# A change to a kernel

A Trainium2 kernel in raw Bass. Each change is traced through the code before it is run; then its result is given, and at the end why.

## The inputs

From the reference program:

~~~python
D_MODEL = 2048
BATCH = 1
SEQ = 256
DEPTH = 1
CTX_LEN = 256
GRID_W = 64
N_DIR = 2
MIX_WIDTH = D_MODEL
GLA_HEADS = 4
GLA_WIDTH = MIX_WIDTH // 2
GLA_DV = GLA_WIDTH // GLA_HEADS
GLA_DK = GLA_DV // 2
GLA_LR = 16
GLA_NORMALIZER = 16.0
MLSTM_HEADS = 4
MLSTM_WIDTH = MIX_WIDTH - GLA_WIDTH
MLSTM_DV = MLSTM_WIDTH // MLSTM_HEADS
MLSTM_DK = MLSTM_DV // 2
CHUNK = 64
D_FF = 128 * ((8 * D_MODEL // 3 + 127) // 128)
CONV_K = 3
EPS = 1e-6
PROJ_SIZES = (GLA_HEADS * GLA_DK, GLA_HEADS * GLA_DK, GLA_WIDTH, GLA_WIDTH, GLA_LR,
              MLSTM_HEADS * MLSTM_DK, MLSTM_HEADS * MLSTM_DK, MLSTM_WIDTH, MLSTM_WIDTH,
              N_DIR * 2 * MLSTM_HEADS)
PROJ_WIDTH = sum(PROJ_SIZES)
PROJ_SPLITS = tuple(int(s) for s in np.cumsum(PROJ_SIZES)[:-1])
DEPTH_2 = 2
PLE_DIM = 256
POOL_EXPAND = 2
E_POOL = POOL_EXPAND * D_MODEL
POOL_WINDOWS = (2, 4, 8, 16)
N_POOL_GROUPS = len(POOL_WINDOWS)
G_POOL = E_POOL // N_POOL_GROUPS
N_HEADS = D_MODEL // 128
V_DIM = 128
def setup_inputs(seed=0):
    out = dict(first_inputs(seed))
    for name, value in second_inputs(seed + 1).items():
        if name != "x":
            out[name + "_2"] = value
    return out
def setup_inputs(seed=0):
    import zlib
    import numpy as np
    out = dict(_drawn_inputs(seed))
    spreads = {}
    factors = {'mlstm_g_norm': 3.092,
     'conv_b': 8.0,
     'post_norm_2': 2.855,
     'pool_scale_2': 3.519,
     'mla_q_norm_2': 6.518,
     'mla_kv_norm_2': 4.033,
     'ple_norm_2': 23.098}
    for name, (base, spread) in spreads.items():
        noise = np.random.default_rng([zlib.crc32(name.encode()), seed]).standard_normal(out[name].shape)
        drawn = base * np.exp(spread * noise) if base else spread * noise
        out[name] = __import__('jax').numpy.asarray(drawn.astype(out[name].dtype))
    for name, factor in factors.items():
        out[name] = (out[name] * factor).astype(out[name].dtype)
    return out
~~~

## The kernel

This version passes the check below. Parts that the changes do not touch are left out, as marked.

~~~python
from contextlib import ExitStack
import numpy as np
import concourse.bass as bass
from concourse import mybir
F32 = mybir.dt.float32
F32R = mybir.dt.float32r
I32 = mybir.dt.int32
I8 = mybir.dt.int8
ALU = mybir.AluOpType
ACT = mybir.ActivationFunctionType
AX = mybir.AxisListType.X
P = 128
D = 2048
KD = D // P
T = 256
HEADS = 4
DK, DV = 128, 256
FF = 5504
KF = FF // P
EPS = 1e-6
# ... lines 21 to 25 left out
SM_SCALE = (128 + 64) ** -0.5
LEVELS = (128, 64, 32, 16, 8, 4, 2, 1)
BLOCKS = 16
SLOT = BLOCKS * P
RING, PAIR = 4, 2
ROUNDS = (8, 2, 7, 7)
# ... lines 32 to 39 stand in the diff
BASE, COUNT, EVAC = {}, {}, {}
_s = _e = 0
for _n, _c, _v in PHASES:
    BASE[_n], COUNT[_n], EVAC[_n] = _s, _c, _e
    _s, _e = _s + _c, _e + _v
STEPS_IN_ALL = _s
MOD_AT = BASE["mix_out"] + 2
STORED, _s = {}, 0
for _n, _c in [("lr", 1), ("key", 8), ("value", 16), ("query", 8), ("gate", 16), ("mix_out", 16), ("up", 2 * KF), ("down", KF),
# ... lines 49 to 53 left out
def place(name, n):
    w = STORED[name] + n
    return w + (EARLY if w < MOD_AT else MSLOTS)
# ... lines 57 to 59 left out
for _n, _c in [("c2", 2 * KD), ("b_mod", 96), ("g1", 16), ("g2", 16), ("gfin", 16), ("conv_w", 9 * KF),
               ("conv_b", KF), ("lr_b", 8), ("gla_g", 2), ("ml_g", 2), ("pre0", 16), ("pre1", 16),
               ("post0", 16), ("post1", 16), ("pscale", 32), ("ple0", 16), ("ple1", 16),
               ("q_norm", 4), ("kv_norm", 4), ("gate_b", 2), ("eps", 1), ("invf", 1), ("halfpi", 1),
               ("corr", 64)]:
    VEC[_n] = _w
    _w += _c
NVEC = _w
KB = 1024
# ... lines 69 to 84 stand in the diff
class Steps:
    def __init__(self, eng, sem, base=0):
        self.eng, self.sem, self.base, self.n = eng, sem, base, 0
    def start(self):
        self.eng.wait_ge(self.sem, self.base)
    def done(self, ins):
        ins.then_inc(self.sem, 1)
        self.n += 1
    def wait(self):
        if self.n:
            self.eng.wait_ge(self.sem, self.base + self.n)
def turns(eng, n, tail=0, lead=0):
    q = max((n - tail) // RING, 0)
    if q > lead + 1:
        for j in range(RING * lead):
            yield j // RING, j % RING
        with eng.Fori(lead, q) as i:
            for r in range(RING):
                yield i, r
    else:
        q = 0
    for j in range(RING * q, n):
        yield j // RING, j % RING
def build(nc, A, out):
    with ExitStack() as ctx:
        sems = {}
        def sem(name):
            if name not in sems:
                sems[name] = ctx.enter_context(nc.semaphore(name))
            return sems[name]
        arena0 = (nc.sbuf_base + 63) // 64 * 64
        ctx.enter_context(nc.sbuf_tensor("arena", [P, (nc.sbuf_usable_end - arena0 - 64) // 4], F32))
        def at(name, cols, kb, dt=F32, rows=P):
            return nc.alloc_sbuf_tensor_at(name, [rows, cols], dt, offset=arena0 + int(kb * KB))
        RAW = [at(f"raw{i}", SLOT, 8 * i) for i in range(RING)]
# ... lines 120 to 122 left out
        mods = at("mods", 192, 67.5)
        eye = at("eye", P, 68.25)
        ones = at("ones", P, 68.75)
        ssq = at("ssq", T, 69.25)
        rs = at("rs", T, 70.25)
# ... lines 128 to 130 left out
        wk = lambda name, cols, kb, dt=F32, rows=P: at(name, cols, W0 + kb, dt, rows)
# ... lines 132 to 178 left out
        R = wk("R", KD * T, 134)
        tmpx = wk("tmpx", T, 118)
        tn = wk("tn", KD * T, 118)
        x2h, x2l = wk("x2h", KD * T, 86, F32R), wk("x2l", KD * T, 102, F32R)
        hh, hl = wk("hh", KF * T, 0, F32R), wk("hl", KF * T, 43, F32R)
# ... lines 184 to 188 left out
        UPW = 16 + T
        xph, xpl = wk("xph", KD * T, 96, F32R), wk("xpl", KD * T, 112, F32R)
# ... lines 191 to 193 left out
        up = [wk("up0", UPW, 128), wk("up1", UPW, 129.0625)]
        ws = [wk("ws0", UPW, 130.125), wk("ws1", UPW, 131.1875)]
        pf = wk("pf", T, 132.25)
        gt = [wk("gt0", 2 * T, 128), wk("gt1", 2 * T, 130)]
        O = wk("O", KD * T, 0)
        ot = wk("ot", KD * T, 16)
        pj0 = wk("pj0", KD * T, 32)
# ... lines 201 to 207 stand in the diff
        kpr = wk("kpr", 2 * T, 24)
        kp = wk("kp", 2 * T, 26)
        cs = wk("cs", 2 * T, 28)
        sg2 = wk("sg2", 16 * T, 32)
        lath, latl = wk("lath", 8 * T, 48, F32R), wk("latl", 8 * T, 56, F32R)
        ssqk = wk("ssqk", T, 30)
# ... lines 214 to 235 left out
        PS = [ctx.enter_context(nc.psum_tensor(f"ps{i}", [P, 512], F32)) for i in range(8)]
        raw_loaded = [sem(f"raw_loaded{i}") for i in range(RING)]
        hi_ready, lo_ready = sem("hi_ready"), sem("lo_ready")
        mod_used = sem("mod_used")
        slot_used = sem("slot_used")
        evacuated = sem("evacuated")
        def v(name, j=0, n=1):
            return vec[:, bass.ds(VEC[name] + j, n)] if not isinstance(j, int) else \
                vec[:, VEC[name] + j:VEC[name] + j + n]
        def blk(t, j, n=1):
            return t[:, bass.ds(j * T, n * T)] if not isinstance(j, int) else t[:, j * T:(j + n) * T]
# ... lines 247 to 255 left out
        def _(sp):
            n = 0
            def freed(u=None, step=None):
                if u is not None:
                    sp.wait_ge(mod_used, u + 1)
                else:
                    sp.wait_ge(lo_ready, 2 * step + 2)
            def load_mod(u):
                nonlocal n
                if u >= RING:
                    if u >= EARLY + RING or u < EARLY:
                        freed(u=u - RING)
                    else:
                        freed(step=MOD_AT - RING + (u - EARLY))
                sp.dma_start(RAW[n % RING][:, :], A["weights"][u if u < EARLY else MOD_AT + u]).then_inc(raw_loaded[n % RING], 16)
                n += 1
            def load_step(step):
                nonlocal n
                if step < RING:
                    freed(u=EARLY - RING + step)
                elif MOD_AT <= step < MOD_AT + RING:
                    freed(u=MSLOTS - RING + (step - MOD_AT))
                else:
# ... lines 279 to 285 stand in the diff
            for step in range(MOD_AT):
                load_step(step)
            for u in range(EARLY, MSLOTS):
                load_mod(u)
            for step in range(MOD_AT, STEPS_IN_ALL):
                load_step(step)
            sp.wait_ge(sem("gate1_used"), 1 + KD)
            sp.dma_start(out, R[:, :]).then_inc(sem("stored"), 16)
            sp.wait_ge(sem("stored"), 16)
        @block.scalar
        def _(act):
            def split(phase, i, r, ahead=2):
                t = where(phase, i, r) + ahead
                if isinstance(t, int) and t >= STEPS_IN_ALL:
                    return
                p = BASE[phase] + r + ahead
                if isinstance(i, int):
                    p += RING * i
                    i = 0
                act.wait_ge(raw_loaded[p % RING], 16 * (i + p // RING + 1 + loads_before(p) // RING))
                if not isinstance(t, int) or t >= 2:
                    act.wait_ge(slot_used, t - 1)
                for h in range(2):
                    c = slice(h * SLOT // 2, (h + 1) * SLOT // 2)
                    act.activation(HI[p % PAIR][:, c], RAW[p % RING][:, c], ACT.Copy).then_inc(hi_ready, 1)
            def round_hi(name, dst, src, quads=4, order=lambda q: q):
                for n in range(quads):
# ... lines 313 to 321 stand in the diff
                    if hi:
                        for b in range(4 * q, 4 * q + 4):
                            ins = act.activation(blk(hi, b), blk(src, b), ACT.Copy, scale=v(gain, b))
                        ins.then_inc(sem("operand_hi"), 1)
                    act.activation(blk(dst, 4 * q, 4), blk(src, 4 * q, 4), ACT.Square).then_inc(sem("squares_ready"), 1)
            def mod_rows(n):
                act.wait_ge(mod_used, MSTART[n + 1])
                act.activation(mrows[n][:, :], PS[7][0:16, :], ACT.Copy).then_inc(sem("mod_rows"), 1)
            act.dma_start(vec[:, :], A["vec"]).then_inc(sem("vec_loaded"), 16)
            act.dma_start(eye[:, :], A["eye"]).then_inc(sem("eye_loaded"), 16)
            act.dma_start(xf[:, :], A["xt"]).then_inc(sem("x_loaded"), 16)
            for dst, name in ((lvl_words, "lvl"), (rep_sel, "rep_sel"), (sel_if, "sel_if"), (w_lr, "w_lr")):
                act.dma_start(dst[:, :], A[name]).then_inc(sem("tables_loaded"), 16)
# ... lines 335 to 337 left out
            for s in range(2):
                act.activation(sq[s][:, :], blk(xf, KD * s, KD), ACT.Square).then_inc(sem("squares_ready"), 1)
            root("n1", rsx[:, :], PS[2][:, :], D)
# ... lines 341 to 346 left out
            act.wait_ge(slot_used, BASE["lr"] + 1)
            act.activation(zlr[:, :], PS[0][:, :], ACT.Copy).then_inc(evacuated, 1)
            kview = K[:, :].rearrange("p (s b t) -> p s b t", s=2, b=8)
            for half, scale in ((0, 1.0), (1, DK ** -0.5)):
                for r in range(4):
                    b = 4 * half + r
                    split("key", half, r)
                    act.wait_ge(slot_used, BASE["key"] + b + 1)
                    act.activation(kview[:, :, b, :], PS[b % 2][:, :].rearrange("p (s t) -> p s t", s=2),
                                   ACT.Copy, scale=scale).then_inc(evacuated, 1)
            with act.Fori(0, 2) as i:
                for r in range(8):
                    split("value", 2 * i, r)
                    if r % 4 == 3:
                        act.wait_ge(slot_used, BASE["value"] + 8 * i + r + 1)
                        for tt in range(4):
                            act.activation(V[:, bass.ds(i * 1024 + (tt * 2048 + (r // 4) * 512), 512)],
                                           PS[4 * (r // 4) + tt][:, :], ACT.Copy).then_inc(evacuated, 1)
# ... lines 365 to 403 left out
            for g in range(2):
                act.wait_ge(sem("gla_sum"), g + 1)
                act.activation(rgrp[:, g * 512:(g + 1) * 512], PS[4 + g][:, :], ACT.Sqrt, bias=v("eps"),
                               scale=1.0 / DV).then_inc(sem("gla_root"), 1)
# ... lines 408 to 426 left out
            for n in range(9):
                h, d = n // 2, n % 2
                if n < 8:
# ... lines 430 to 432 left out
                    for t in range(2, 4):
                        c = t * 64 + 32 * d + h
                        act.activation(W[:, t * T:(t + 1) * T], blk(neg_g, 4 * d + h), ACT.Exp,
                                       bias=gtok[:, c:c + 1]).then_inc(sem("w_ctx"), 1)
                    act.wait_ge(sem("w_arg"), n + 1)
                    act.activation(W[:, 0:2 * T], W[:, 0:2 * T], ACT.Exp).then_inc(sem("w_x"), 1)
                if n >= 2 and d == 0:
                    act.wait_ge(sem("ml_h"), h)
                    act.activation(tmpo[:, :], blk(omix, 2 * h - 2, 2), ACT.Square).then_inc(sem("ml_sq"), 1)
                    act.wait_ge(sem("ml_sum"), h)
                    act.activation(rden[(h - 1) % 2][:, :], PS[7][:, 0:T], ACT.Sqrt, bias=v("eps"),
                                   scale=1.0 / DV).then_inc(sem("ml_root"), 1)
# ... lines 445 to 450 left out
            def ff_silu(j, b):
                act.wait_ge(sem("conv"), 9 * j + 9)
                act.activation(sil[b][:, :], acc[b][:, :], ACT.Silu, bias=v("conv_b", j)).then_inc(sem("ff_silu"), 1)
            def ff_hi(j, b):
                act.wait_ge(sem("ff_made"), j + 1)
                act.activation(blk(hh, j), ht[b][:, :], ACT.Copy).then_inc(sem("ff_hi"), 1)
            for i, r in turns(act, 2 * KF, lead=1):
                split("up", i, r)
                j, b = 2 * i + r // 2, r // 2
                first = isinstance(i, int) and i == 0 and r < 2
                if r % 2 == 0:
# ... lines 462 to 465 left out
                    act.wait_ge(slot_used, where("up", i, r) + 1)
                    if not isinstance(i, int) or i:
                        act.wait_ge(sem("ff_silu"), j - 1)
                    act.activation(pad[b][:, :].rearrange("p (y x) -> p y x", x=66)[:, 1:1 + GRID_H, 1:1 + GRID_W],
                                   PS[r][:, 0:T].rearrange("p (y x) -> p y x", x=GRID_W), ACT.Copy).then_inc(sem("pad_ready"), 1)
                    act.activation(acc[b][:, :], PS[r][:, 0:T], ACT.Copy, scale=v("conv_w", 9 * j + 4)).then_inc(sem("gate_used"), 1)
                elif not first:
# ... lines 473 to 484 stand in the diff
                    u = 2 * i + r // 2
                    if r % 2:
                        act.wait_ge(sem("pool_made"), u + 1)
                        act.activation(blk(ph, u), pf[:, :], ACT.Copy).then_inc(sem("pool_hi"), 1)
                        act.wait_ge(evacuated, EVAC["pool_in"] + (4 * i + (r + 1)))
                        act.activation(blk(sg, u), blk(sg, u), ACT.Silu).then_inc(sem("sg_ready"), 1)
            for i, r in turns(act, 16):
                split("group", i, r)
                s = 4 * i + r
                act.wait_ge(evacuated, EVAC["group"] + s + 1)
                act.activation(blk(y2h, 2 * s, 2), gt[r % 2][:, :], ACT.Copy).then_inc(sem("y2_hi"), 1)
            def p_operand(tag, ptr, pth):
                act.dma_start(ptr[:, :], A["pt"][:, tag * 2 * T:(tag + 1) * 2 * T]).then_inc(sem(f"p{tag}_loaded"), 16)
                act.wait_ge(sem(f"p{tag}_loaded"), 16)
                act.activation(pth[:, :], ptr[:, :], ACT.Copy).then_inc(sem(f"p{tag}_hi"), 1)
            def proj(tag, pj, s):
                split(f"proj{tag}", 0, s)
                act.wait_ge(slot_used, BASE[f"proj{tag}"] + s + 1)
                for b in range(4):
                    ins = act.activation(blk(pj, 8 * s + 2 * b, 2), PS[4 + b][:, :], ACT.Copy)
                ins.then_inc(evacuated, 1)
# ... lines 506 to 511 left out
            def gate(tag, tail=0):
                name = f"plegate{tag}"
                for i, r in turns(act, 16, tail, lead=1):
                    u = 4 * i + r
                    split(name, i, r)
                    act.wait_ge(evacuated, EVAC[name] + u + 1)
                    act.activation(sgt[r % 2][:, :], sgt[r % 2][:, :], ACT.Sigmoid).then_inc(sem(f"gate{tag}_ready"), 1)
# ... lines 519 to 522 left out
            def gated_hi(u):
                act.wait_ge(sem("gate0_used"), u + 2)
                act.activation(blk(xmh, u), blk(R, u), ACT.Copy, scale=v("pre1", u)).then_inc(sem("operand_hi"), 1)
            act.wait_ge(slot_used, BASE["pool_out"])
# ... lines 527 to 550 left out
            for s in range(6):
# ... lines 552 to 555 left out
                for b in range(2):
                    dst = blk(qn, 4 * s + 2 * b, 2) if s < 4 else blk(qraw, 2 * b, 2)
# ... lines 558 to 572 left out
            for n in range(NH + 3):
                if n < NH:
# ... lines 575 to 577 left out
                    for t, c in ((0, slice(0, P)), (1, slice(P, 3 * P))):
                        act.activation(p_[n % 3][:, c], s_[n % 2][:, c], ACT.Exp, bias=stat[:, 8 * n + t:8 * n + t + 1],
                                       scale=SM_SCALE, accum_out=stat[:, 8 * n + 2 + t:8 * n + 3 + t]).then_inc(sem("p_exp"), 1)
# ... lines 581 to 598 left out
        def _(dve):
            own = Steps(dve, sem("vector_steps"))
            def split(phase, i, r, ahead=2):
                t = where(phase, i, r) + ahead
                if isinstance(t, int) and t >= STEPS_IN_ALL:
                    return
                p = BASE[phase] + r + ahead
                for h in range(2):
                    c = slice(h * SLOT // 2, (h + 1) * SLOT // 2)
                    dve.wait_ge(hi_ready, 2 * t + h + 1)
                    dve.tensor_tensor(LO[p % PAIR][:, c], RAW[p % RING][:, c], HI[p % PAIR][:, c].bitcast(F32),
                                      ALU.subtract).then_inc(lo_ready, 1)
            def recip(name, dst):
                dve.wait_ge(sem("norm_root"), reached("root", name, 1))
                own.done(dve.reciprocal(dst, dst))
                own.wait()
            def rest(name, q, hi, lo, src, at=None):
                dve.wait_ge(sem("operand_hi"), reached("hi", name, q + 1))
                q = q if at is None else at
                dve.tensor_tensor(blk(lo, 4 * q, 4), blk(src, 4 * q, 4), blk(hi, 4 * q, 4).bitcast(F32),
                                  ALU.subtract).then_inc(sem("operand_rest"), 1)
# ... lines 620 to 639 left out
            def gained_rest(name, q, src, gain, hi, lo):
                dve.wait_ge(sem("operand_hi"), reached("hi", name, q + 1))
                for b in range(4 * q, 4 * q + 4):
                    ins = dve.scalar_tensor_tensor(blk(lo, b), blk(src, b), v(gain, b), blk(hi, b).bitcast(F32),
                                                   ALU.mult, ALU.subtract)
                ins.then_inc(sem("operand_rest"), 1)
            def add_squares(name, src, count=4):
                dve.wait_ge(sem("squares_ready"), reached("squares", name, count))
                dve.tensor_reduce(ssq[:, :], src[:, 0:KD * T].rearrange("p (k t) -> p t k", t=T), AX,
                                  ALU.add).then_inc(sem("ssq_ready"), 1)
# ... lines 650 to 662 left out
                                  ALU.add).then_inc(sem("ssq_ready"), 1)
# ... lines 664 to 707 left out
            for n in range(8):
                step = 1 if n < 4 else -1
                for s, dst in ((0, cumx), (1, cumc)):
                    src = loga[:, n * 512 + s * T:n * 512 + (s + 1) * T][:, ::step]
# ... lines 712 to 807 left out
            for n in range(9):
# ... lines 809 to 824 left out
                if n >= 1:
# ... lines 826 to 837 left out
                    n2 = PS[4 + d][:, :].rearrange("p (a t) -> p a t", t=T)
# ... lines 839 to 861 left out
            for i, r in turns(dve, 16):
# ... lines 863 to 867 left out
                dve.wait_ge(evacuated, EVAC["mix_out"] + u + 1)
                accumulate(Steps(dve, sem("square_steps"), reached("steps", "n2") + 2 * u), blk(R, u), tmpx)
# ... lines 870 to 874 left out
            def ff_product(j, b):
                dve.wait_ge(sem("ff_silu"), j + 1)
                dve.wait_ge(slot_used, BASE["up"] + 2 * j + 2)
                if not isinstance(j, int) or j >= 2:
                    dve.wait_ge(sem("ff_x"), j - 1)
                dve.tensor_tensor(ht[b][:, :], sil[b][:, :], PS[2 * b + 1][:, 0:T], ALU.mult).then_inc(sem("ff_made"), 1)
            def ff_rest(j, b):
                dve.wait_ge(sem("ff_hi"), j + 1)
                dve.tensor_tensor(blk(hl, j), ht[b][:, :], blk(hh, j).bitcast(F32), ALU.subtract).then_inc(sem("ff_x"), 1)
            TAPS = ((accb, 0), (acc, 1), (accb, 2), (acc, 3), (accb, 6), (acc, 5), (accb, 8), (acc, 7))
            def conv(j, b, steps):
                pv = pad[b][:, :].rearrange("p (y x) -> p y x", x=66)
                for n in steps:
                    if n >= 2:
                        dve.wait_ge(sem("conv"), 9 * j + (n if n == 8 else n - 1))
                    if n == 8:
                        dve.tensor_tensor(acc[b][:, :], acc[b][:, :], accb[b][:, :], ALU.add).then_inc(sem("conv"), 1)
                        continue
                    total, t = TAPS[n]
# ... lines 894 to 896 left out
                    ins = dve.tensor_scalar(a3, window, tap, None, ALU.mult) if n == 0 else \
                        dve.scalar_tensor_tensor(a3, window, tap, a3, ALU.mult, ALU.add)
                    ins.then_inc(sem("conv"), 1)
            for i, r in turns(dve, 2 * KF, lead=1):
                split("up", i, r)
                j, b = 2 * i + r // 2, r // 2
                first = isinstance(i, int) and i == 0 and r < 2
                if r % 2 == 0:
                    if not first:
                        ff_product(j - 1, 1 - b)
                    dve.wait_ge(sem("gate_used"), j + 1)
                    if not isinstance(j, int) or j >= 2:
                        dve.wait_ge(sem("conv"), 9 * j - 9)
                    conv(j, b, range(5))
                else:
                    conv(j, b, range(5, 9))
                    if not first:
# ... lines 914 to 946 stand in the diff
                            dve.wait_ge(sem("pool_hi"), u + 1)
                            dve.tensor_tensor(blk(pl, u), pf[:, :], blk(ph, u).bitcast(F32), ALU.subtract).then_inc(sem("pool_x"), 1)
                            continue
                        buf = up[r // 2]
                        st = Steps(dve, sem("window_steps"), 8 * sum(range(2, g + 2)) + (g + 2) * (u - 8 * g))
                        dve.wait_ge(slot_used, where("pool_in", i, r) + 1)
                        dve.wait_ge(sem("pool_x"), u)
                        dve.tensor_tensor(buf[:, 16:UPW], PS[r][:, 0:T], rs[:, :], ALU.mult).then_inc(evacuated, 1)
                        dve.wait_ge(evacuated, EVAC["pool_in"] + (4 * i + (r + 1)))
                        src = buf
                        for l in range(g + 1):
                            dst, lag = ws[l % 2], 1 << l
                            st.done(dve.tensor_tensor(dst[:, 16:UPW], src[:, 16:UPW], src[:, 16 - lag:UPW - lag], ALU.add))
                            st.wait()
                            src = dst
                        st.done(dve.tensor_tensor(src[:, 16:32], src[:, 16:32], v("corr", 16 * g, 16), ALU.mult))
                        st.wait()
                        dve.scalar_tensor_tensor(pf[:, :], src[:, 16:UPW], 1.0 / WINDOWS[g], buf[:, 16:UPW],
                                                 ALU.mult, ALU.subtract).then_inc(sem("pool_made"), 1)
            dve.wait_ge(sem("sg_ready"), 32)
            for i, r in turns(dve, 16):
                split("group", i, r)
                s = 4 * i + r
                dve.wait_ge(slot_used, where("group", i, r) + 1)
# ... lines 971 to 975 left out
                ins.then_inc(evacuated, 1)
                dve.wait_ge(sem("y2_hi"), s + 1)
                dve.tensor_tensor(blk(y2l, 2 * s, 2), gt[r % 2][:, :], blk(y2h, 2 * s, 2).bitcast(F32),
                                  ALU.subtract).then_inc(sem("y2_x"), 1)
            def p_rest(tag, ptr, pth, ptl):
                dve.wait_ge(sem(f"p{tag}_hi"), 1)
                dve.tensor_tensor(ptl[:, :], ptr[:, :], pth[:, :].bitcast(F32), ALU.subtract).then_inc(sem(f"p{tag}_x"), 1)
            def after_block(tag, squares, xh_, xl_):
                split(f"proj{tag}", 0, 0)
                recip(f"post{tag}", rs[:, :])
                for q in range(5):
                    if q < 4:
                        for b in range(4 * q, 4 * q + 4):
                            own.done(dve.scalar_tensor_tensor(blk(O, b), blk(O, b), v(f"post{tag}", b), rs[:, :], ALU.mult, ALU.mult))
                        own.wait()
                        dve.tensor_tensor(blk(R, 4 * q, 4), blk(R, 4 * q, 4), blk(O, 4 * q, 4), ALU.add).then_inc(sem("part_ready"), 1)
# ... lines 992 to 1008 left out
                    dve.wait_ge(sem("operand_hi"), reached("hi", "m", 1) + u)
                    dve.scalar_tensor_tensor(blk(xml, u), blk(R, u), v("pre1", u), blk(xmh, u).bitcast(F32),
                                             ALU.mult, ALU.subtract).then_inc(sem("operand_rest"), 1)
# ... lines 1012 to 1063 left out
            for j in range(26):
                split("mla_in", j // 4, j % 4)
                dst = blk(ql, j) if j < 8 else blk(kpr, j - 8) if j < 10 else blk(sg2, j - 10)
# ... lines 1067 to 1081 left out
            dve.wait_ge(sem("operand_rest"), reached("x", "lat", 2))
# ... lines 1083 to 1094 left out
            for n in range(NH + 4):
                if n < NH:
# ... lines 1097 to 1101 left out
                    dve.tensor_tensor(s_[b][:, :], PS[b][:, 0:3 * P], maska[:, :], ALU.add).then_inc(sem("s_masked"), 1)
# ... lines 1103 to 1105 left out
                    own.wait()
                    dve.tensor_scalar(stat[:, c:c + 2], stat[:, c + 4:c + 6], -SM_SCALE, None, ALU.mult).then_inc(sem("s_max"), 1)
                if 1 <= n <= NH:
# ... lines 1109 to 1112 left out
                    own.wait()
# ... lines 1114 to 1122 left out
                if n >= 4:
                    h = n - 4
                    dve.wait_ge(sem("y3_hi"), h + 1)
                    dve.tensor_tensor(blk(y3l, h), yt[h % 2][:, :], blk(y3h, h).bitcast(F32), ALU.subtract).then_inc(sem("y3_x"), 1)
            clear_ssq()
            p_rest(1, ptr1, pth1, ptl1)
            for i, r in turns(dve, 16):
                split("mla_out", i, r)
                u = 4 * i + r
                dve.wait_ge(evacuated, EVAC["mla_out"] + u + 1)
                accumulate(Steps(dve, sem("square_steps"), reached("steps", "post1") + 2 * u), blk(O, u), tmpq)
# ... lines 1134 to 1136 left out
        def _(pe):
            def mm3(o, wh, wl, ah, al, start, stop, swap=False):
                kw = dict(skip_group_check=True)
                if swap:
                    pe.matmul(o, ah, wh, start=start, stop=False, **kw)
                    pe.matmul(o, ah, wl, start=False, stop=False, **kw)
                    return pe.matmul(o, al, wh, start=False, stop=stop, **kw)
# ... lines 1144 to 1153 stand in the diff
                    ins = product(n, HI[p][:, c], LO[p][:, c])
                ins.then_inc(slot_used, 1)
# ... lines 1156 to 1162 stand in the diff
                    return mm3(PS[bank][:, 0:T], h, l, blk(ah, n), blk(al, n), n == 0, n == 15)
                slot(phase, i, r, product)
            def out_major(phase, i, r, ah, al, operand=None):
                u = 4 * i + r
                if not isinstance(u, int) or EVAC[phase] + u - 1 > 0:
                    pe.wait_ge(evacuated, EVAC[phase] + u - 1)
                out_block(phase, i, r, ah, al, r % 2, operand)
            def sum_squares(name, kind, o=None, src=None):
                done = dict(SHARED[kind])[name]
                pe.wait_ge(sem({"steps": "square_steps", "ssq": "ssq_ready"}[kind]), reached(kind, name, done))
                src = ssq[:, :] if src is None else src
                o = PS[2][:, 0:T] if o is None else o
                pe.matmul(o, ones[:, :], src, start=True, stop=True, skip_group_check=True).then_inc(sem("norm_sum"), 1)
            def add_squares(name, src, o, quads=4):
                per = dict(SHARED["squares"])[name] // quads
                for q in range(quads):
                    pe.wait_ge(sem("squares_ready"), reached("squares", name, per * (q + 1)))
                    for b in range(KD // quads * q, KD // quads * (q + 1)):
                        ins = pe.matmul(o, ones[:, :], blk(src, b), start=b == 0, stop=b == KD - 1, skip_group_check=True)
                ins.then_inc(sem("norm_sum"), 1)
            def mod_block(u, n, place, g, start=False, stop=False):
                k = 4 * (u % 4) + n
                lo = k * MW + 2 * (MGROUPS - 1 - g)
                ins = pe.matmul(PS[7][0:16, :], cwin[:, lo:lo + 16], RAW[place][:, n * 512:(n + 1) * 512], start=start, stop=stop,
                                skip_group_check=True)
# ... lines 1188 to 1195 left out
            def fill(count):
                for _ in range(count):
# ... lines 1198 to 1201 left out
                    if n == 0:
                        pe.wait_ge(raw_loaded[q % RING], 16 * (q // RING + 1))
# ... lines 1204 to 1207 left out
            pe.wait_ge(sem("ssq_ready"), reached("ssq", "n1", 2))
            pe.wait_ge(sem("ones_ready"), 1)
            pe.matmul(PS[2][:, :], ones[:, :], ssqx[:, :], start=True, stop=True).then_inc(sem("norm_sum"), 1)
# ... lines 1211 to 1216 left out
            def both(phase, i, r, bank):
                o = PS[bank][:, :].rearrange("p (s t) -> p s t", s=2)
                def product(n, h, l):
                    if phase == "lr" and n % 4 == 0:
                        pe.wait_ge(sem("operand_rest"), reached("x", "x1", n // 2 + 2))
                    return mm3(o, h, l, xhv[:, :, n, :], xlv[:, :, n, :], n == 0, n == 15)
# ... lines 1223 to 1231 left out
            with pe.Fori(0, 2) as i:
                for r in range(8):
# ... lines 1234 to 1236 left out
                    def product(n, h, l):
                        for tt in range(4):
                            k, s = 4 * q + n, tt // 2
                            c = slice((s * KD + k) * T + (tt % 2) * P, (s * KD + k) * T + (tt % 2 + 1) * P)
                            ins = mm3(PS[4 * g + tt][:, :], h, l, xh[:, c], xl[:, c], k == 0, k == 15, swap=True)
                        return ins
# ... lines 1243 to 1260 left out
            for d in range(2):
# ... lines 1262 to 1271 left out
                for g in range(2):
                    if d:
                        pe.wait_ge(sem("state_ready"), 2)
                    for h in (2 * g, 2 * g + 1):
                        for t in range(2):
                            ins = pe.matmul(PS[2 + g][:, (h % 2) * DV:(h % 2 + 1) * DV], kend_t[:, t * 512 + h * P:t * 512 + (h + 1) * P],
                                            V[:, (2 + t) * 2048 + h * DV:(2 + t) * 2048 + (h + 1) * DV], start=t == 0, stop=t == 1,
                                            skip_group_check=True)
# ... lines 1280 to 1282 left out
            for n in range(2 * NL):
# ... lines 1284 to 1293 left out
                for a in range(4 if l == 0 else 8):
# ... lines 1295 to 1300 left out
                    ins = pe.matmul(o, qk[n % 2][:, ck:ck + P], qk[n % 2][:, cq:cq + P], start=True, stop=True,
                                    skip_group_check=True)
# ... lines 1303 to 1366 left out
            for n in range(9):
                h, d = n // 2, n % 2
                if n < 8:
# ... lines 1370 to 1375 left out
                    for a in range(3):
                        if a == 2 and n:
                            pe.wait_ge(sem("ml_taken"), n)
                        for t in range(4):
                            vc = t * 2048 + 1024 + h * DV + a * P
                            w = V[:, vc:vc + P] if a < 2 else ones[:, :]
                            o = PS[4 + d][:, a * T:(a + 1) * T] if a < 2 else PS[6][:, 0:T]
                            ins = pe.matmul(o, w, W[:, t * T:(t + 1) * T], start=t == 0, stop=t == 3, skip_group_check=True)
                    ins.then_inc(sem("ml_done"), 1)
                if n >= 2 and d == 0:
# ... lines 1386 to 1390 left out
                    for a in range(2):
                        ins = pe.matmul(PS[7][:, 0:T], ones[:, :], tmpo[:, a * T:(a + 1) * T], start=a == 0, stop=a == 1)
                    ins.then_inc(sem("ml_sum"), 1)
            for i, r in turns(pe, 16, lead=1):
                out_major("mix_out", i, r, yh, yl, "y")
            sum_squares("n2", "steps")
            for i, r in turns(pe, 2 * KF, lead=1):
# ... lines 1398 to 1407 stand in the diff
                        PS[n // 2][:, (n % 2) * T:(n % 2 + 1) * T], h, l, blk(ah, u), blk(al, u), first and n % 2 == 0, False))
                for r in range(4):
                    one(0, r, r, first=r == 0)
                n = COUNT[phase] // 4
                with pe.Fori(1, n) as i:
                    for r in range(4):
# ... lines 1414 to 1427 stand in the diff
                pe.wait_ge(evacuated, EVAC["group"] + u - 1)
                slot("group", i, r, lambda n, h, l: mm3(
                    PS[r % 2][:, (n // 8) * T:(n // 8 + 1) * T], h, l, blk(ph, 8 * i + n % 8), blk(pl, 8 * i + n % 8),
                    n % 8 == 0, n % 8 == 7))
            pe.wait_ge(sem("y2_x"), 16)
            k_major("pool_out", y2h, y2l)
            def proj(tag, pth, ptl, s):
                if s:
                    pe.wait_ge(evacuated, EVAC[f"proj{tag}"] + 1)
                slot(f"proj{tag}", 0, s, lambda n, h, l: mm3(
                    PS[4 + n // 4][:, (n // 2 % 2) * T:(n // 2 % 2 + 1) * T], h, l, blk(pth, n % 2), blk(ptl, n % 2),
                    n % 2 == 0, n % 2 == 1))
            def gate(tag, gh, gl, tail=0):
                for i, r in turns(pe, 16, tail, lead=1):
                    out_major(f"plegate{tag}", i, r, gh, gl, f"ple{tag}")
                    if isinstance(i, int) and i + r == 0:
                        sum_squares(f"ple{tag}", "ssq")
# ... lines 1445 to 1458 left out
            pe.wait_ge(sem("operand_rest"), reached("x", "lat", 2))
            pe.wait_ge(evacuated, EVAC["uq"])
            for name, n_slots, first in (("uq", 6, 0), ("uk", 4, 4)):
                for s in range(n_slots):
                    e = EVAC[name] + (s - 1)
                    pe.wait_ge(evacuated, e)
# ... lines 1465 to 1467 left out
            for s in range(4):
                pe.wait_ge(evacuated, EVAC["uv"] + s - 1)
                def product(n, h, l):
                    for t in range(2):
                        c = slice((4 + n) * T + t * P, (4 + n) * T + (t + 1) * P)
                        ins = mm3(PS[2 * (s % 2) + t][:, :], h, l, lath[:, c], latl[:, c], n == 0, n == 3, swap=True)
                    return ins
# ... lines 1475 to 1477 left out
            for n in range(NH + 3):
                if n < NH:
# ... lines 1480 to 1482 left out
                    for t in range(2):
# ... lines 1484 to 1486 left out
                        for a in range(2):
                            ins = pe.matmul(o, qp[row:row + 32, (4 * a + m) * T + t * P:(4 * a + m) * T + (t + 1) * P],
                                            kp[row:row + 32, a * T:a * T + (t + 1) * P], start=False, stop=a == 1,
                                            skip_group_check=True)
# ... lines 1491 to 1499 left out
                if n >= 3:
# ... lines 1501 to 1508 left out
                    pe.matmul(o[:, P:T], vb, w[:, 2 * P:3 * P], start=False, stop=True,
                              skip_group_check=True).then_inc(sem("pv_done"), 1)
# ... lines 1511 to 1536 left out
def lay_out(x):
    A = {}
# ... lines 1539 to 1622 left out
~~~

## The check

Each version is built for the chip and then run in the instruction-level simulator with its race detector on. The run must end, and the outputs must be finite and agree with the reference within bounds. A version can fail by a data race, a semaphore race, a deadlock, NaN or inf, wrong values, a read of memory that it has not written, or a refusal by the build. The simulator fills memory that was never written with NaN and refuses most reads of bytes that still belong to an earlier tile.

## Change 1, to the kernel above

~~~diff
--- before.py
+++ after.py
@@ -32,8 +32,9 @@
 MGROUPS = max(ROUNDS)
 MSTART = [4 * sum(ROUNDS[:n]) for n in range(len(ROUNDS) + 1)]
 EARLY, MSLOTS = MSTART[2], MSTART[-1]
+DOWN_SLOTS = (KF + 3) // 4
 PHASES = [("lr", 1, 1), ("key", 8, 8), ("value", 16, 16), ("query", 8, 8),
-          ("gate", 16, 16), ("mix_out", 16, 16), ("up", 2 * KF, 0), ("down", KF, 0),
+          ("gate", 16, 16), ("mix_out", 16, 16), ("up", 2 * KF, 0), ("down", 4 * DOWN_SLOTS, 16),
           ("pool_in", 64, 64), ("group", 16, 16), ("pool_out", 32, 0), ("proj0", 2, 2),
           ("plegate0", 16, 16), ("mla_in", 26, 26), ("uq", 6, 6), ("uk", 4, 4), ("uv", 4, 4),
           ("mla_out", 16, 16), ("proj1", 2, 2), ("plegate1", 16, 16)]
@@ -69,16 +70,16 @@
 FILL = (16, 4, 4, 4, 12, 12, 48)
 TWO_PI = (6.28125, 0.00193500518798828125, float(2 * np.pi - 6.28125 - 0.00193500518798828125))
 SHARED = {
-    "sum": [(n, 1) for n in ("n1", "n2", "nf", "np", "post0", "ple0", "m", "q", "kv", "post1", "ple1")],
-    "root": [(n, 1) for n in ("n1", "n2", "nf", "np", "post0", "ple0", "m", "q", "kv", "post1", "ple1")],
+    "sum": [(n, 1) for n in ("n1", "n2", "np", "nf", "post0", "ple0", "m", "q", "kv", "post1", "ple1")],
+    "root": [(n, 1) for n in ("n1", "n2", "np", "nf", "post0", "ple0", "m", "q", "kv", "post1", "ple1")],
     "ssq": [("n1", 2)] + [(n, 1) for n in ("np", "ple0", "ple1")],
-    "part": [(n, 4) for n in ("nf", "np", "ple0", "ple1")],
-    "squares": [("n1", 2), ("nf", 4), ("np", 4), ("post0", 8), ("ple0", 4), ("ple1", 4)],
+    "part": [(n, 4) for n in ("ple0", "ple1")],
+    "squares": [("n1", 2), ("post0", 8), ("ple0", 4), ("ple1", 4)],
     "steps": [("n2", 32), ("m", 32), ("q", 8), ("kv", 8), ("post1", 32)],
 }
 SHARED["made"] = [("x1", 8), ("y", 4), ("n2", 4), ("lat", 2)]
 for _k in ("hi", "x"):
-    SHARED[_k] = [("x1", 8), ("y", 4), ("n2", 4), ("np", 4), ("ple0", 4), ("m", 16), ("lat", 2), ("ple1", 4)]
+    SHARED[_k] = [("x1", 8), ("y", 4), ("n2", 4), ("np", 16), ("ple0", 4), ("m", 16), ("lat", 2), ("ple1", 4)]
 def reached(kind, name, n=0):
     names = [a for a, _ in SHARED[kind]]
     return sum(c for _, c in SHARED[kind][:names.index(name)]) + n
@@ -201,7 +202,10 @@
         pth0, ptl0, ptr0 = wk("pth0", 2 * T, 48, F32R), wk("ptl0", 2 * T, 50, F32R), wk("ptr0", 2 * T, 52)
         gxh, gxl = wk("gxh", KD * T, 64, F32R), wk("gxl", KD * T, 80, F32R)
         sgt = [wk("sgt0", T, 54), wk("sgt1", T, 55)]
-        sqp = wk("sqp", KD * T, 64)
+        nsq = [wk("nsq0", T, 86), wk("nsq1", T, 87)]
+        psq = [wk("psq0", T, 88), wk("psq1", T, 89)]
+        ssqn, rs1 = wk("ssqn", T, 90), at("rs1", T, 69.25)
+        gp, eps2 = wk("gp", KD, 92), wk("eps2", 1, 92.5)
         rsq = wk("rsq", T, 14.5)
         xmh, xml = wk("xmh", KD * T, 96, F32R), wk("xml", KD * T, 112, F32R)
         ql = wk("ql", 8 * T, 16)
@@ -279,7 +283,14 @@
                     freed(step=step - RING)
                 name = [k for k in BASE if BASE[k] <= step][-1]
                 k = step - BASE[name]
-                sp.dma_start(RAW[n % RING][:, :], A["weights"][place(name, k)]).then_inc(raw_loaded[n % RING], 16)
+                if name == "down":
+                    q, k = k // DOWN_SLOTS, 4 * (k % DOWN_SLOTS)
+                    units = min(4, KF - k)
+                    w = place("down", k)
+                    sp.dma_start(RAW[n % RING][:, 0:512 * units].rearrange("p (a c) -> p a c", c=512),
+                                 A["weights"][w:w + units, :, 512 * q:512 * (q + 1)].rearrange("a p c -> p a c")).then_inc(raw_loaded[n % RING], 16)
+                else:
+                    sp.dma_start(RAW[n % RING][:, :], A["weights"][place(name, k)]).then_inc(raw_loaded[n % RING], 16)
                 n += 1
             for u in range(EARLY):
                 load_mod(u)
@@ -313,9 +324,9 @@
                     act.wait_ge(sem("operand_made"), reached("made", name, n + 1))
                     q = order(n)
                     act.activation(blk(dst, 4 * q, 4), blk(src, 4 * q, 4), ACT.Copy).then_inc(sem("operand_hi"), 1)
-            def root(name, dst, src, n):
+            def root(name, dst, src, n, eps=v("eps")):
                 act.wait_ge(sem("norm_sum"), reached("sum", name, 1))
-                act.activation(dst, src, ACT.Sqrt, bias=v("eps"), scale=1.0 / n).then_inc(sem("norm_root"), 1)
+                act.activation(dst, src, ACT.Sqrt, bias=eps, scale=1.0 / n).then_inc(sem("norm_root"), 1)
             def square(name, dst, src, gain=None, hi=None):
                 for q in range(4):
                     act.wait_ge(sem("part_ready"), reached("part", name, q + 1))
@@ -473,12 +484,27 @@
                     ff_hi(j - 1, 1 - b)
             ff_silu(KF - 1, 0)
             ff_hi(KF - 1, 0)
-            for i, r in turns(act, KF):
-                split("down", i, r)
-            square("nf", tn, R)
-            root("nf", rs[:, :], PS[0][:, 0:T], D)
-            square("np", sqp, R, "pre0", xph)
-            root("np", rs[:, :], PS[4][:, 0:T], D)
+            def down_hi(o):
+                act.wait_ge(evacuated, EVAC["down"] + o + 1)
+                act.activation(blk(xph, o), blk(R, o), ACT.Copy, scale=gp[:, o:o + 1]).then_inc(sem("operand_hi"), 1)
+            def down_squares(o):
+                if o >= 2:
+                    act.wait_ge(sem("down_sum"), 2 * (o - 1))
+                act.activation(nsq[o % 2][:, :], blk(R, o), ACT.Square).then_inc(sem("down_sq"), 1)
+                act.activation(psq[o % 2][:, :], blk(R, o), ACT.Square, scale=v("gfin", o)).then_inc(sem("down_sq"), 1)
+            act.wait_ge(sem("gp_ready"), 1)
+            for s in range(4 * DOWN_SLOTS):
+                split("down", s // RING, s % RING)
+                q, k = s // DOWN_SLOTS, s % DOWN_SLOTS
+                if q and k < 4:
+                    down_hi(4 * (q - 1) + k)
+                    down_squares(4 * (q - 1) + k)
+            for o in range(KD - 4, KD):
+                down_hi(o)
+            for o in range(KD - 4, KD):
+                down_squares(o)
+            root("np", rs[:, :], PS[5][:, 0:T], D, eps2[:, :])
+            root("nf", rs1[:, :], PS[4][:, 0:T], D)
             with act.Fori(0, 16) as i:
                 for r in range(4):
                     split("pool_in", i, r)
@@ -914,33 +940,54 @@
                         ff_rest(j - 1, 1 - b)
             ff_product(KF - 1, 0)
             ff_rest(KF - 1, 0)
-            for i, r in turns(dve, KF):
-                split("down", i, r)
-            dve.wait_ge(slot_used, BASE["down"] + KF)
-            for b in range(KD):
-                ins = dve.scalar_tensor_tensor(blk(R, b), PS[b // 2][:, (b % 2) * T:(b % 2 + 1) * T],
-                                               mods[:, 160 + 2 * b:161 + 2 * b], blk(R, b), ALU.mult, ALU.add)
-                if b % 4 == 3:
-                    ins.then_inc(sem("part_ready"), 1)
-            recip("nf", rs[:, :])
-            for q in range(5):
-                if q < 4:
-                    for b in range(4 * q, 4 * q + 4):
-                        ins = dve.scalar_tensor_tensor(blk(R, b), blk(R, b), v("gfin", b), rs[:, :], ALU.mult, ALU.mult)
-                    ins.then_inc(sem("part_ready"), 1)
-                if q:
-                    gained_rest("np", q - 1, R, "pre0", xph, xpl)
-            add_squares("np", sqp)
             for t in (up[0], up[1], ws[0]):
                 own.done(dve.memset(t[:, :], 0.0))
             dve.memset(ws[1][:, :], 0.0).then_inc(sem("ups_zeroed"), 1)
+            own.done(dve.memset(eps2[:, :], EPS * EPS))
+            own.wait()
+            dve.tensor_tensor(gp[:, :], v("gfin", 0, KD), v("pre0", 0, KD), ALU.mult).then_inc(sem("gp_ready"), 1)
+            dve.wait_ge(sem("gp_ready"), 1)
+            def down_rest(o):
+                dve.wait_ge(sem("operand_hi"), reached("hi", "np", o + 1))
+                dve.scalar_tensor_tensor(blk(xpl, o), blk(R, o), gp[:, o:o + 1], blk(xph, o).bitcast(F32),
+                                         ALU.mult, ALU.subtract).then_inc(sem("operand_rest"), 1)
+            def down_sums(o):
+                dve.wait_ge(sem("down_sq"), 2 * o + 2)
+                if o:
+                    dve.wait_ge(sem("down_sum"), 2 * o)
+                for total, t in ((ssq, nsq), (ssqn, psq)):
+                    ins = dve.tensor_tensor(total[:, :], total[:, :], t[o % 2][:, :], ALU.add) if o else \
+                        dve.tensor_copy(total[:, :], t[0][:, :])
+                    ins.then_inc(sem("down_sum"), 1)
+            for s in range(4 * DOWN_SLOTS):
+                split("down", s // RING, s % RING)
+                q, k = s // DOWN_SLOTS, s % DOWN_SLOTS
+                if q and k < 4:
+                    down_rest(4 * (q - 1) + k)
+                    down_sums(4 * (q - 1) + k)
+                if k == DOWN_SLOTS - 1:
+                    dve.wait_ge(slot_used, BASE["down"] + s + 1)
+                    for a in range(4):
+                        o = 4 * q + a
+                        c = slice((a % 2) * T, (a % 2 + 1) * T)
+                        dve.scalar_tensor_tensor(blk(R, o), PS[4 + 2 * (q % 2) + a // 2][:, c], mods[:, 160 + 2 * o:161 + 2 * o],
+                                                 blk(R, o), ALU.mult, ALU.add).then_inc(evacuated, 1)
+            for o in range(KD - 4, KD):
+                down_rest(o)
+            for o in range(KD - 4, KD):
+                down_sums(o)
+            dve.wait_ge(sem("down_sum"), 2 * KD)
+            dve.scalar_tensor_tensor(ssqn[:, :], ssq[:, :], EPS, ssqn[:, :], ALU.mult, ALU.add).then_inc(sem("ssq_ready"), 1)
             dve.wait_ge(sem("ups_zeroed"), 1)
             recip("np", rs[:, :])
+            recip("nf", rs1[:, :])
             for g in range(4):
                 with dve.Fori(4 * g, 4 * g + 4) as i:
                     for r in range(4):
                         split("pool_in", i, r)
                         u = 2 * i + r // 2
+                        if r == 3:
+                            dve.scalar_tensor_tensor(blk(R, i), blk(R, i), v("gfin", i), rs1[:, :], ALU.mult, ALU.mult)
                         if r % 2:
                             dve.wait_ge(slot_used, where("pool_in", i, r) + 1)
                             dve.tensor_tensor(blk(sg, u), PS[r][:, 0:T], rs[:, :], ALU.mult).then_inc(evacuated, 1)
@@ -1144,10 +1191,10 @@
                 pe.matmul(o, wh, ah, start=start, stop=False, **kw)
                 pe.matmul(o, wh, al, start=False, stop=False, **kw)
                 return pe.matmul(o, wl, ah, start=False, stop=stop, **kw)
-            def slot(phase, i, r, product, count=BLOCKS):
+            def slot(phase, i, r, product, count=BLOCKS, used=BLOCKS):
                 s = where(phase, i, r)
                 p = (BASE[phase] + r) % PAIR
-                for n in range(count):
+                for n in range(min(count, used)):
                     if n % (count // 2) == 0:
                         pe.wait_ge(lo_ready, 2 * s + n // (count // 2) + 1)
                     c = slice(n * SLOT // count, (n + 1) * SLOT // count)
@@ -1156,7 +1203,7 @@
             def out_block(phase, i, r, ah, al, bank, operand=None):
                 def product(n, h, l):
                     if operand and isinstance(i, int) and i + r == 0:
-                        if operand == "m":
+                        if operand in ("m", "np"):
                             pe.wait_ge(sem("operand_rest"), reached("x", operand, n + 1))
                         elif n % 4 == 0:
                             pe.wait_ge(sem("operand_rest"), reached("x", operand, n // 4 + 1))
@@ -1398,10 +1445,18 @@
                 if not isinstance(i, int) or i:
                     pe.wait_ge(sem("ff_made" if r % 2 else "gate_used"), 2 * i + (r // 2 - 1))
                 out_block("up", i, r, x2h, x2l, r, "n2")
-            pe.wait_ge(sem("gate_used"), KF)
-            pe.wait_ge(sem("ff_made"), KF)
-            pe.wait_ge(sem("ff_x"), KF)
-            pe.wait_ge(sem("norm_root"), reached("root", "n2", 1))
+            for s in range(4 * DOWN_SLOTS):
+                q, j = s // DOWN_SLOTS, 4 * (s % DOWN_SLOTS)
+                units = min(4, KF - j)
+                if q >= 2 and j == 0:
+                    pe.wait_ge(evacuated, EVAC["down"] + 4 * (q - 1))
+                def product(n, h, l):
+                    k, a = j + n // 4, n % 4
+                    if q == 0 and a == 0 and k in (0, KF - 2, KF - 1):
+                        pe.wait_ge(sem("ff_x"), max(k, KF - 3) + 1)
+                    return mm3(PS[4 + 2 * (q % 2) + a // 2][:, (a % 2) * T:(a % 2 + 1) * T], h, l, blk(hh, k), blk(hl, k),
+                               k == 0 and a % 2 == 0, False)
+                slot("down", s // RING, s % RING, product, used=4 * units)
             def k_major(phase, ah, al):
                 def one(i, r, u, first=False):
                     return slot(phase, i, r, lambda n, h, l: mm3(
@@ -1414,14 +1469,14 @@
                         one(i, r, 4 * i + r)
                 for u in range(4 * n, COUNT[phase]):
                     one(n, u % 4, u)
-            k_major("down", hh, hl)
-            add_squares("nf", tn, PS[0][:, 0:T])
             for i, r in turns(pe, 64, lead=1):
                 if not isinstance(i, int) or i:
                     pe.wait_ge(evacuated, EVAC["pool_in"] + (4 * i + (r - 3)))
                 out_block("pool_in", i, r, xph, xpl, r, "np")
                 if isinstance(i, int) and i + r == 0:
-                    sum_squares("np", "ssq", PS[4][:, 0:T])
+                    pe.wait_ge(sem("ssq_ready"), reached("ssq", "np", 1))
+                    pe.matmul(PS[5][:, 0:T], ones[:, :], ssqn[:, :], start=True, stop=True, skip_group_check=True).then_inc(sem("norm_sum"), 1)
+                    pe.matmul(PS[4][:, 0:T], ones[:, :], ssq[:, :], start=True, stop=True, skip_group_check=True).then_inc(sem("norm_sum"), 1)
             for i, r in turns(pe, 16):
                 u = 4 * i + r
                 pe.wait_ge(sem("pool_x"), 8 * i + 8)
~~~

### Trace

1. The hunks, in order.
   - PHASES: `down` becomes 44 slots (DOWN_SLOTS = 11) with 16 evacuations.
   - SHARED: `np` precedes `nf` in sum and root, `nf`/`np` leave part and squares, and hi/x of `np` become 16.
   - Buffers: `sqp` goes; `nsq`, `psq`, `ssqn`, `gp`, `eps2` come at work 86 to 92.5 KB; `rs1` comes at arena 69.25.
   - SP: `down` loads gather up to four k blocks times 512 columns.
   - ACT: `root` takes eps; new `down_hi`, `down_squares`, roots from PS[5] and PS[4].
   - DVE: evacuation per group of four outputs, running sums, earlier memsets, gain of R moved into pool_in.
   - PE: `slot` takes `used`; `down` uses PS[4..7]; two ones-matmuls after pool_in slot 0.

2. Phase bases. `down` starts at 65 + 86 = 151 and pool_in at 195. `STORED` still counts KF for down, so `place` is unchanged. HI/LO parity is `(BASE[phase] + r) % PAIR` on PE and `p % PAIR` with p = BASE + r + ahead on ACT and DVE; both follow the new base. MOD_AT is 51, before the change. EVAC["down"] = 1+8+16+8+16+16 = 65, and pool_in's is 81. Sixteen DVE increments fill the gap.

3. Loads. Step 151 gives q=0, k=0, units=4: RAW[:, 512a : 512a+512] receives block a, columns 0:512. Step 161 gives k=40, units=3: only columns 0:1536. Step 194 gives q=3, k=40, columns 1536:2048 of each source block. Does the split read unwritten bytes at 1536:2048? That slot was filled by an earlier full load and `freed` waited for lo_ready, so the bytes are old but written. PE stops at n=11 with `used=12`, so the stale products never enter. The waits in `slot` still fall at n=0 and n=8. The DMA keeps partitions in dim 0 and a contiguous last dim, as the Trainium skill's DMA page asks.

4. PE products. Block n of a slot is columns 128n, that is unit n//4 and output n%4, matching k = j + n//4 and a = n%4. The middle slot s=16 has q=1, j=20, using PS[6], PS[7]. `start` is true for k==0 and a even. Does a=1 accumulate onto old data? The PSUM page states that first_mm clears the bits of the whole bank, so a=1 (start False) overwrites at its first matmul and adds after. a=0 has its own columns and its bits are set before; nothing starts again in that bank within the group. Correct.

5. Readiness of hh/hl. k=0 waits ff_x 41, k=41 waits 42, k=42 waits 43. These cover blocks 0..40, 41 and 42. `ff_rest` waits ff_hi, so hh is covered too. DVE issues `ff_rest(42)` before its down loop and needs no finished down slot; no cycle. The deleted waits on gate_used and ff_made protected banks 0..3; down now uses 4..7, and pool_in's first write to PS[0..3] follows ff_x 43, which implies ff_made 43 and, through conv and silu, gate_used 43. The deleted n2 root wait covered PS[2]; the operand of n2 is counted through operand_made, and down no longer writes PS[2]. Some lines of n2 are left out.

6. Bank reuse. q=2 waits evacuated 69, q=3 waits 73; DVE increments four per group after `slot_used` BASE+s+1 at k=10. While DVE reads PS[4],[5] of q=0, PE writes PS[6],[7]. No same-bank pair.

7. Deadlock trial. ACT at s=11 splits slot 13, waiting slot_used 163 (slots through 11 done); PE slot 11 needs the split DVE did at s=9. Then `down_hi(0)` waits evacuated 66, which DVE gives at s=10 after splitting slot 12, whose hi came from ACT s=10. DVE at s=11 needs hi of 13, already issued. `down_squares(2)` waits down_sum 2, given by `down_sums(0)` at DVE s=11. At the tail, ACT `down_squares(12)` waits 22, the sums of o=0..10; `down_squares(14)` waits 26, the sum of 12, which needs only down_hi 12..15 and down_sq 26. It runs through. ACT split at s=43 waits slot_used 195: all 44 slots, which do not depend on it.

8. Overlaps. `nsq`..`eps2` (86 to 92.5) lie in `x2h` (86 to 102), which up matmuls read. DVE writes `eps2` and `gp` after `ff_product(42)`, which waited slot_used 65+84+2 = 151: all up slots complete. ACT waits gp_ready before any nsq write. `xph` (96..112) and `xpl` (112..128) are written only after group 0, later still. hh/hl end at 86. Pool buffers may reach this area (placement left out), but DVE writes them only after both `recip` calls, so after both matmuls and roots.

9. Is the earlier memset of up/ws at 128..132.25 a hazard? tn used that area before. Convolution buffers are placed in omitted lines. ACT's readers there are finished since `ff_rest(42)` waited ff_hi 43. Only `ff_rest(42)` on DVE itself may be reading `ht[0]` ahead of the memset. The overlap cannot be decided from printed lines; no printed reader contradicts it. `xpl` ends exactly at 128, so the zeros survive.

10. ssq and rs1 share bytes at 69.25. DVE's combination reads ssq before ssq_ready; PE's ssq matmul raises norm_sum for nf; ACT writes rs1 only after that count (`reached("sum","nf",1)` = 4). PE issues PS[5] (np) first, then PS[4] (nf), matching the new order. The next ssq writers come after pool_in on DVE. Both sum matmuls follow all evacuations.

11. Same-engine reads. `down_sums(o)` waits down_sum 2o before reading its totals; the last combination waits 32. `gp` waits gp_ready. `down_rest` reads R written by DVE, covered by ACT's evacuated wait and operand_hi. A wait or an explicit drain is needed because the VectorE page says the DRAIN after every DVE op does not make a same-engine read after write safe. The in-place R gain at r==3 is followed by an evacuated-incrementing op, and later waits pass it before `after_block`.

12. Arithmetic. r is R after down. The second norm's divisor after gaining by gfin is sqrt((mean((g r)^2) + eps(mean r^2 + eps))/(mean r^2 + eps)). The combined scale on r·gfin·pre0 is 1/sqrt(mean((g r)^2) + eps·mean r^2 + eps^2). `ssqn = EPS*ssq + ssqn` with bias EPS^2 gives it. R itself gets gfin·rs1, blocks i = 0..15, one per iteration. Correct.

13. Counts. part_ready loses both users and both SHARED entries; squares likewise. ssq_ready is raised once for np. operand_hi and operand_rest rise 16 times, and `out_block` waits n+1 for "np". `sqp` lay on gxh's bytes, so another use in omitted lines is improbable.

14. Weighing. No fault was found. The riskiest new access is rs1 over ssq, closed by ACT's norm_sum wait for nf. What remains is the early memset beside unseen placements. The forecast is that the version passes.

Verdict before the run: it passes the check (chance of passing: 82 in 100).

### Result

The version passed the check. It also gave the right result on a Trainium2 chip.

## Why change 1 passed

A near version failed with a data race:

~~~text
PsumBankConflict: PSUM bank conflict (core 0): Activation READ(ps4) and the earlier PE WRITE(ps4) both use PSUM bank 4, partitions 0-31, and nothing orders them: the earlier instruction is PE instruction #10154 and engine Activation is only synchronized with PE instructions through #10153.
Prior Instruction I-13127 :  PE Matmult out=[dt.float32@ps4_set:[[512, 128], [1, 256]]] in=[dt.float32@ssq_61_set:[[256, 128], [1, 256]], dt.float32@ones_60_set:[[128, 128], [1, 128]]] start_tensor_calc=True stop_tensor_calc=True tile_size=(128, 128) tile_position=(0, 0)  update:S[norm_sum]++1
[cut]
~~~

From that version to this one:

~~~diff
--- before.py
+++ after.py
@@ -504,5 +504,5 @@
             for o in range(KD - 4, KD):
                 down_squares(o)
-            root("np", rs[:, :], PS[4][:, T:2 * T], D, eps2[:, :])
+            root("np", rs[:, :], PS[5][:, 0:T], D, eps2[:, :])
             root("nf", rs1[:, :], PS[4][:, 0:T], D)
             with act.Fori(0, 16) as i:
@@ -1476,5 +1476,5 @@
                 if isinstance(i, int) and i + r == 0:
                     pe.wait_ge(sem("ssq_ready"), reached("ssq", "np", 1))
-                    pe.matmul(PS[4][:, T:2 * T], ones[:, :], ssqn[:, :], start=True, stop=True, skip_group_check=True).then_inc(sem("norm_sum"), 1)
+                    pe.matmul(PS[5][:, 0:T], ones[:, :], ssqn[:, :], start=True, stop=True, skip_group_check=True).then_inc(sem("norm_sum"), 1)
                     pe.matmul(PS[4][:, 0:T], ones[:, :], ssq[:, :], start=True, stop=True, skip_group_check=True).then_inc(sem("norm_sum"), 1)
             for i, r in turns(pe, 16):
~~~

The easiest break is at the two new norm sums. PE issues the `ssqn` matmul and then the `ssq` matmul with no wait between them. ACT waits `norm_sum` for "np" only, which the first increment meets, and then reads the first sum while the second matmul may still be writing.

Here the first sum is in `PS[5][:, 0:T]` and the second in `PS[4][:, 0:T]`, so that read and that write use different banks. `root("nf", rs1[:, :], PS[4][:, 0:T], D)` waits for one more increment before it reads bank 4.

The near version put the first sum in `PS[4][:, T:2 * T]`. Its message names the pair: an Activation read of ps4 against PE Matmult I-13127, whose input is `ssq`, with ACT synchronized only through PE #10153 and the write at #10154. The columns were disjoint, but the bank was the same. The rule is in the message and on the Trainium skill's PSUM page: two engines must be kept apart by bank and 32-partition quadrant, not by address. Before the change, the two sums had separate banks, PS[0] and PS[4], and distinct phases.

`rs1` over `ssq` is safe too, because ACT writes it only after the `ssq` matmul's increment.

The trace in hindsight. The forecast was right. Step 10 came nearest: it gave the order, `PS[5]` for np first and `PS[4]` for nf second, and closed the reuse of `ssq` bytes by `rs1` with a `norm_sum` count of 4. It never asked whether ACT's read of the first sum meets PE's second write in one bank, and step 6 tested only DVE against PE, so the separation that decides the case was not weighed. Step 9 left the early memset beside unseen placements, and step 13 called another use of `sqp` "improbable", a guess. The passing run reported no fault at either.

To carry over. When a change issues two PE results back to back and another engine reads the first after only its own increment, check that the second write goes to a different PSUM bank; disjoint columns of one bank are not enough.
